# A change to a kernel

A Trainium2 kernel in raw Bass. Each change is traced through the code before it is run; then its result is given, and at the end why.

## The inputs

From the reference program:

~~~python
D_MODEL = 1024
BATCH = 1
SEQ = 128
DEPTH = 2
DEC_BATCH = 1
DEC_SEQ = 256
PAST_LEN = 128
GRID_W = 64
N_MOD = 6
EPS = 1e-6
POOL_WIDTH = 256
POOL_GROUPS = 4
POOL_GROUP_CH = POOL_WIDTH // POOL_GROUPS
POOL_WINDOWS = (2, 4, 8, 16)
SSD_WIDTH = 256
SSD_HEAD_DIM = 64
SSD_HEADS = SSD_WIDTH // SSD_HEAD_DIM
SSD_GROUPS = 2
SSD_STATE = 128
SSD_CONV = 5
SSD_CHUNK = 128
SSD_CONV_CH = SSD_WIDTH + 2 * SSD_GROUPS * SSD_STATE
ATT_HEADS = 4
ATT_HEAD_DIM = 64
ATT_QK = 2 * ATT_HEAD_DIM
ATT_V = 2 * ATT_HEAD_DIM
ATT_WIDTH = ATT_HEADS * ATT_V
Q_BLOCK = 128
ROPE_THETA = 10000.0
MIX_WIDTH = POOL_WIDTH + SSD_WIDTH + ATT_WIDTH
IN_COLS = POOL_WIDTH + SSD_WIDTH + SSD_CONV_CH + 2 * SSD_HEADS + 2 * ATT_HEADS * ATT_QK + ATT_HEADS * ATT_V
PEER_HEADS = 8
PEER_KEYS = 128
PEER_EXPERTS = PEER_KEYS * PEER_KEYS
PEER_TOPK = 16
PEER_QDIM = 256
PEER_HALF = PEER_QDIM // 2
PEER_BLOCK = 128
kernel_name = "hybrid_pool_ssd_diffattn_peer_dit_step"
~~~

The reference program's inputs, by name, type and shape:

~~~text
x_prompt: float32 [1, 128, 1024]
x_sample: float32 [1, 256, 1024]
cache_attn_k: float32 [1, 2, 128, 4, 128]
cache_attn_v: float32 [1, 2, 128, 4, 128]
state_ssd_fwd: float32 [1, 2, 4, 64, 128]
state_ssd_bwd: float32 [1, 2, 4, 64, 128]
c: float32 [1, 1024]
c_ctx: float32 [1024]
mod_w: float32 [2, 1024, 6144]
mod_b: float32 [2, 6144]
norm1_w: float32 [2, 1024]
norm2_w: float32 [2, 1024]
w_in: float32 [2, 1024, 2824]
pool_w: float32 [2, 4, 64, 64]
pool_scale: float32 [2, 256]
ssd_conv_w: float32 [2, 768, 5]
ssd_conv_b: float32 [2, 768]
ssd_A_log: float32 [2, 2, 4]
ssd_dt_bias: float32 [2, 2, 4]
ssd_D: float32 [2, 2, 4]
ssd_norm_w: float32 [2, 256]
attn_lambda: float32 [2, 4, 64]
attn_subln_w: float32 [2, 128]
w_out: float32 [2, 1024, 1024]
peer_wq: float32 [2, 1024, 2048]
peer_keys: float32 [2, 2, 8, 128, 128]
peer_u: float32 [2, 16384, 1024]
peer_v: float32 [2, 16384, 1024]
final_norm_w: float32 [1024]
~~~

## The kernel

This version passes the check below. Parts that the changes do not touch are left out, as marked.

~~~python
from contextlib import ExitStack
import numpy as np
import concourse.bass as bass
from concourse import mybir
ALU = mybir.AluOpType
ACT = mybir.ActivationFunctionType
F32 = mybir.dt.float32
U32 = mybir.dt.uint32
AX_X = mybir.AxisListType.X
P = 128
D = 1024
DB = D // P
# ... lines 13 to 17 left out
CONV_BLOCKS = 6
TAPS = 5
ATT_HEADS = 4
ATT_SCALE = 64 ** -0.5
PEER_HEADS = 8
TOPK = 16
EXPERTS = 128 * 128
PICKS = PEER_HEADS * TOPK
CHUNK = 512
# ... lines 27 to 32 stand in the diff
LAG = 19
GAP = 3
CELLS = ((0, 1, 16), (1, 1, 8), (2, 2, 5), (4, 4, 3), (8, 8, 1))
PACKED = sum(rows * columns for _, rows, columns in CELLS)
NEG = -1e30
RANK = 1024.0
# ... lines 39 to 56 left out
PARTS = ((0, 4), (4, 8))
W_IN = {"pz": (0, 512), "xb0": (512, 512), "xb1": (1024, 264), "q": (1288, 512), "k": (1800, 512), "v": (2312, 512)}
def shape_constants():
    j, i = np.arange(P)[:, None], np.arange(P)[None, :]
    parts = {
        "ident": (j == i).astype(np.float32),
        "tri": np.concatenate([(j <= i), (j >= i)], 1).astype(np.float32),
# ... lines 64 to 90 left out
    lat = np.concatenate(bands[:4], 1).astype(np.float32)
    ctx = np.concatenate(bands[4:], 1).astype(np.float32)
    return where, np.concatenate(list(parts.values()), 1).astype(np.float32), lat, ctx
class Marks:
    def __init__(self, sems, known):
        self.sems, self.known, self.reached, self.total = sems, known, {}, {}
    def mark(self, name, *key, n=1):
        self.total[name] = self.total.get(name, 0) + n
        self.reached[name, *key] = self.total[name]
        return self.sems[name], n
    def after(self, name, *key):
        if not self.known:
            return self.sems[name], 1
# ... lines 104 to 110 stand in the diff
    jobs, events = known or ({}, {})
    stack = ExitStack()
    with stack:
        def sb(name, cols, dt=F32, rows=P):
            return stack.enter_context(nc.sbuf_tensor(name, [rows, cols], dt))
        sems = {n: stack.enter_context(nc.semaphore(n)) for n in EVENTS}
        for n in range(BANKS):
            sems["psum_full", n] = stack.enter_context(nc.semaphore(f"psum_full{n}"))
            sems["psum_taken", n] = stack.enter_context(nc.semaphore(f"psum_taken{n}"))
# ... lines 120 to 123 left out
        M = Marks(sems, events)
        mark, after = M.mark, M.after
# ... lines 126 to 135 left out
        work = sb("work", 18220)
# ... lines 137 to 153 left out
        ident, ones = c("ident"), c("ones")
        tri = [c("tri", 0, P), c("tri", P, P)]
        mask = [c("mask", 0, P), c("mask", P, P)]
        def region(at, n):
            return work[:, at:at + n]
# ... lines 159 to 162 left out
        def latent_layout():
# ... lines 164 to 167 left out
            L.pz = [region(3072 + t * 512, 512) for t in range(2)]
            L.xraw, L.decay = blocks_of(4096, 6, 260), region(4096, 1024)
            L.conv = blocks_of(5656, 6, 256)
            L.nat = [region(7192 + t * 512, 512) for t in range(2)]
# ... lines 172 to 175 left out
            L.wT = [region(12312 + a * 384, 384) for a in range(2)]
            L.v_cached = region(13592, 512)
            L.rope_tmp = region(14104, 1024)
            L.mixed, L.xw = region(14104, 512), region(14616, 512)
            L.enter0, L.enter1 = region(15640, 512), region(16152, 512)
# ... lines 181 to 187 stand in the diff
            L.cand = region(14872, PEER_HEADS * PACKED)
            L.packed_p, L.place, L.passed = (region(15360 + i * PICKS, PICKS) for i in range(3))
            L.hot = [region(0, 2048), region(2048, 2048)]
            L.top_v = region(16920, 256)
            L.top_i = region(17176, 256).bitcast(U32)
# ... lines 193 to 195 left out
            L.half_p = region(17944, 128).bitcast(U32)
            L.half_f = [region(18072, 128), region(16664, 128)]
            return L
        def context_layout(early):
            L = Layout()
# ... lines 201 to 207 stand in the diff
            L.xraw, L.decay = blocks_of(3584, 6, P + 4), region(3584, 1024)
            L.conv = blocks_of(4608, 6, P)
            L.nat = [region(5376, 512)]
            L.qT, L.kT = blocks_of(5888, 4, P), blocks_of(6400, 4, P)
            L.mixed, L.xw = region(6912, 512), region(7424, 512)
            L.y_nat, L.o_nat = [region(7936, 256)], [region(8192, 512)]
# ... lines 214 to 231 left out
        ss = small[:, 16:20]
# ... lines 233 to 235 left out
        e_sum = small[:, 32:40]
        dot2 = small[:, 40:44]
        cumsum = small[:, 44:92]
        conv_w = par[:, 0:30].rearrange("p (b n) -> p b n", b=6)
        columns = par[:, 30:41]
        conv_b, y_w, pool_s, subln = par[:, 30:36], par[:, 36:38], par[:, 38:40], par[:, 40:41]
        dt_bias, a_log, d_skip = par[:, 42:50], par[:, 50:58], par[:, 58:66]
        d_sum, lam = par[:, 66:70], par[:, 70:71]
# ... lines 244 to 247 left out
        dta = par[:, 472:488]
# ... lines 249 to 269 left out
        def bank(*key):
            return psum[number(key) % BANKS]
# ... lines 272 to 274 left out
        def full(*key):
            return sems["psum_full", number(key) % BANKS], number(key) // BANKS + 1
        def take(*key):
            took.append(key)
            return sems["psum_taken", number(key) % BANKS], 1
        def taken(*key):
            return sems["psum_taken", number(key) % BANKS], number(key) // BANKS + 1
# ... lines 282 to 295 left out
        for st in steps:
# ... lines 297 to 383 left out
        def _(sp):
            def load(dst, src, name, *key):
                sp.dma_start(dst, src).then_inc(*mark(name, *key, n=16))
            def load_chunk(*key):
# ... lines 388 to 391 left out
                if kind == "mod":
                    src, at, width = io["mod_w"][key[1]], key[2] * CHUNK, CHUNK
                elif kind in ("wo", "wq"):
                    src, at, width = io["w_out" if kind == "wo" else "peer_wq"][key[1] // 2], key[2] * CHUNK, CHUNK
                else:
                    src, (at, width) = io["w_in"][key[1] // 2], W_IN[kind]
                sp.dma_start(chunk_line(*key), src[:, DB * at:DB * (at + width)]).then_inc(w_landed[w_place[n]], 16)
            def load_params(layer):
                if layer:
                    last = steps[2 * layer - 1]
                    sp.wait_ge(*taken("pm", last.k, 1))
                    sp.wait_ge(*taken("oT", last.k, last.T - 1))
# ... lines 404 to 414 left out
            for st in steps:
# ... lines 416 to 436 left out
                if not st.lat:
                    sp.wait_ge(*taken("k", k, 0))
# ... lines 439 to 441 left out
                if st.lat:
                    sp.wait_ge(*after("picked", k - 1, steps[k - 1].T - 1))
                    sp.wait_ge(*after("states_out", layer))
                    sp.wait_ge(*after("h1", k, st.T - 1))
# ... lines 446 to 449 left out
                    sp.wait_ge(*full("pz", k, st.T - 1))
# ... lines 451 to 453 left out
                else:
                    sp.wait_ge(*taken("v", k, 0))
# ... lines 456 to 464 left out
                if not st.lat:
                    sp.wait_ge(*taken("st", k))
# ... lines 467 to 470 left out
                sp.wait_ge(*full("o", k, st.T - 1, ATT_HEADS - 1))
# ... lines 472 to 519 left out
        def _(pe):
            mm, tr = nc.tensor.matmul, nc.tensor.transpose
# ... lines 522 to 565 left out
            def turn_h(st, which, only=None):
                name = ("hT1", "hT2")[which]
                for t in range(st.T) if only is None else (only,):
                    pe.wait_ge(*after(("h1", "h2")[which], st.k, t))
# ... lines 570 to 587 left out
            def conv_project(st, blocks, key):
                pe.wait_ge(*chunk_landed(*key))
                w = chunk(*key)
                for i, bb in enumerate(blocks):
# ... lines 592 to 595 left out
                    ins.then_inc(*made("xb", st.k, bb))
            def tile_ahead(st):
                widen_first(st)
                turn_h(st, 0, 0)
                pe.wait_ge(*taken("hT1", st.k, 0, 1))
                project(st, "q", CHUNK, only=0)
                project(st, "k", CHUNK, only=0)
            def opening(st):
# ... lines 604 to 610 left out
                pe.wait_ge(*taken("hT1", k, T - 1, 1))
# ... lines 612 to 615 left out
            def dense(st):
                k, T, N = st.k, st.T, st.N
# ... lines 618 to 631 left out
                pe.wait_ge(*after("dta", k))
# ... lines 633 to 638 left out
                for t in range(T):
                    if st.lat:
                        pe.wait_ge(*after("rope", k, t))
                    else:
                        pe.wait_ge(*taken("k", k, t))
# ... lines 644 to 651 left out
                pe.wait_ge(*taken("pz", k, T - 1))
                for pair in range(2):
                    p = job(pe, "pl", k, pair)
                    for r in range(2):
                        g = 2 * pair + r
                        for ti in range(T):
                            ins = mm(p[64 * r:64 * r + 64, 0:N], st.L.pz[ti][:, g * 64:(g + 1) * 64],
                                     st.L.band[:, (g * T + ti) * N:(g * T + ti + 1) * N], start=(ti == 0), stop=(ti == T - 1))
                    ins.then_inc(*made("pl", k, pair))
                for pair in range(2):
                    p = job(pe, "pm", k, pair)
                    pe.wait_ge(*taken("pl", k, pair))
                    for r in range(2):
                        ins = mm(p[64 * r:64 * r + 64, 0:N], pool_w[64 * r:64 * r + 64, pair, :],
                                 st.L.pooledT[64 * r:64 * r + 64, pair, 0:N], start=True, stop=True)
# ... lines 667 to 669 left out
                pe.wait_ge(*after("conv", k))
                for t in range(T):
                    p = job(pe, "xbn", k, t)
                    for b in range(4):
                        ins = tr(p[:, b * P:(b + 1) * P], st.L.conv[:, b, t * P:(t + 1) * P], ident)
                    ins.then_inc(*made("xbn", k, t))
                p = job(pe, "st", k)
                for d in range(2):
                    t = d if st.lat else 0
                    pe.wait_ge(*after("xw", k, d))
                    for g in range(2):
                        o = d * 256 + g * P
                        b_nat = st.L.nat[t][:, 256 + g * P:256 + (g + 1) * P]
                        x_w = st.L.xw[:, o:o + P]
                        ins = mm(p[:, o:o + P], *((b_nat, x_w) if st.lat else (x_w, b_nat)), start=True, stop=True)
                ins.then_inc(*made("st", k))
                yield "xw"
                modulate_at(st, "states")
                modulation_beside(st, "states")
                for t in range(T):
                    yield ("decay", t)
                    if k == 1:
                        add_groups(("next", "last")[t])
                    p = job(pe, "cb", k, t)
                    for g in range(2):
# ... lines 695 to 708 stand in the diff
                        pe.wait_ge(*after("init_in", st.layer))
                        pe.wait_ge(*taken("st", k))
                        for d in range(2):
                            state = st.L.enter0 if d == t else st.L.enter1
                            for g in range(2):
                                o = d * 256 + g * P
                                ins = mm(p[:, o:o + P], st.L.conv[:, 4 + g, t * P:(t + 1) * P], state[:, o:o + P],
# ... lines 716 to 725 stand in the diff
                for t in range(T):
                    p = job(pe, "yT", k, t)
                    pe.wait_ge(*after("y_n", k, t))
                    for b in range(2):
                        ins = tr(p[:, b * P:(b + 1) * P], st.L.y_nat[t][:, b * P:(b + 1) * P], ident)
# ... lines 731 to 733 left out
                def scores_of(t, h):
                    for m in range(2):
                        p = job(pe, "s", k, t, h, m)
                        mm(p[:, 0:st.NK], st.L.qT[64 * m:64 * m + 64, h, t * P:(t + 1) * P], st.L.kT[64 * m:64 * m + 64, h, 0:st.NK],
                           start=True, stop=True).then_inc(*made("s", k, t, h, m))
                def turn_o(t):
                    p = job(pe, "oT", k, t)
                    pe.wait_ge(*after("o_n", k, t))
                    for b in range(4):
                        ins = tr(p[:, b * P:(b + 1) * P], st.L.o_nat[t][:, b * P:(b + 1) * P], ident)
                    ins.then_inc(*made("oT", k, t))
                if st.lat:
# ... lines 746 to 748 left out
                for i, (t, h) in enumerate(heads):
# ... lines 750 to 752 left out
                    for kt in range(st.NK // P):
                        ins = tr(p[:, kt * P:(kt + 1) * P], st.L.prob[i % 2][0][:, kt * P:(kt + 1) * P], ident)
                    ins.then_inc(*made("wT", k, t, h))
                    p = job(pe, "o", k, t, h)
                    pe.wait_ge(*taken("wT", k, t, h))
                    for kt in range(st.NK // P):
                        v = st.L.v_nat[kt] if kt < T else st.L.v_cached
                        ins = mm(p[:, 0:P], st.L.wT[i % 2][:, kt * P:(kt + 1) * P], v[:, h * P:(h + 1) * P],
# ... lines 761 to 772 left out
                pe.wait_ge(*taken("oT", k, T - 1))
# ... lines 774 to 784 left out
                pe.wait_ge(*taken("hT2", k, T - 1, 1))
# ... lines 786 to 793 left out
                for b in range(16):
# ... lines 795 to 801 left out
                    if k == 0 and b == 7:
                        pe.wait_ge(*taken("pq", k, 7))
# ... lines 804 to 808 left out
                pe.wait_ge(*taken("pq", k, 15))
# ... lines 810 to 819 left out
            def gather(kind, k, t, i):
                if kind == "s" and t == 0 and i == PICKS // SHARE - 1:
                    pe.wait_ge(*taken("modr", "last"))
# ... lines 823 to 834 left out
                for half in range(2):
                    for j in range(4):
                        at = (r + j) % SHARE * QUAD
                        ins = mm(acc[half][QUAD * j:QUAD * (j + 1), :], w[:, at:at + QUAD],
# ... lines 839 to 843 left out
        def _(act):
            A = nc.scalar.activation
            def copy_sum(name):
                members = MOD_SUMS[name]
                if name != "first":
                    act.wait_ge(*full("modr", list(MOD_SUMS)[list(MOD_SUMS).index(name) - 1]))
                act.wait_ge(*after("mod_used", *members[-1]))
                A(mod_part[name], acc[members[0][0]][:, :], ACT.Copy).then_inc(*mark("mod_copied", name))
            def widen(st, vec, name, dst):
                for half in range(2):
                    act.wait_ge(*full(name, st.k, vec, half))
                    ins = A(dst[:, half * CHUNK:(half + 1) * CHUNK], bank(name, st.k, vec, half)[:, :], ACT.Copy)
                    ins.then_inc(*take(name, st.k, vec, half))
# ... lines 857 to 861 left out
            def widen_second(st):
# ... lines 863 to 865 left out
                act.wait_ge(*after("h1", st.k, st.T - 1))
                widen(st, 4, "mod_a", mod_a)
                widen(st, 3, "mod_b", mod_b)
            def modulation_first():
                copy_sum("first")
# ... lines 871 to 876 stand in the diff
                        if st.k == 0:
                            act.wait_ge(*after("x_in", 2))
                        elif st.k == 1:
                            act.wait_ge(*after("x_in", 1))
                        else:
# ... lines 882 to 885 left out
                    A(hn[st.X + t][:, :], x[st.X + t][:, :], ACT.Square, accum_out=ss[:, col:col + 1])\
                        .then_inc(*mark("ss", st.k, which, t))
            def turn_h(st, which, only=None):
                name = ("hT1", "hT2")[which]
                for t in range(st.T) if only is None else (only,):
                    for half in range(2):
                        carry(st.L.hT[which][:, 4 * half:4 * half + 4, t * P:(t + 1) * P],
                              bank(name, st.k, t, half)[:, :].rearrange("p (b n) -> p b n", b=4), name, st.k, t, half)
            def tile_ahead(st):
# ... lines 895 to 898 left out
                for name, where_to in (("q", 0), ("k", 512)):
                    carry(st.L.qk[0][:, where_to:where_to + 512], bank(name, st.k, 0)[:, :], name, st.k, 0)
            def opening(st):
# ... lines 902 to 908 left out
                if k and st.lat:
                    act.wait_ge(*after("newv", st.layer))
                for name, where_to in (("q", 0), ("k", 512)):
                    for t in (1,) if st.ahead else range(T):
                        carry(st.L.qk[t][:, where_to:where_to + 512], bank(name, k, t)[:, :], name, k, t)
                    yield ("in", where_to // 512)
            def dense(st):
                k, T, N = st.k, st.T, st.N
                for t in range(T):
                    carry(st.L.v_nat[t], bank("v", k, t)[:, :], "v", k, t)
                yield ("in", 2)
# ... lines 920 to 929 stand in the diff
                    act.wait_ge(*after("par_in", st.layer))
                    A(a_log, a_log, ACT.Exp).then_inc(*mark("par_ready", st.layer))
                    act.wait_ge(*after("par_lam", st.layer))
                    A(dot2[:, 0:2], dot2[:, 0:2], ACT.Exp).then_inc(*mark("lam", st.layer))
                act.wait_ge(*after("dt_abs", k))
                A(dt_u[:, 0:8 * T], dt_u[:, 0:8 * T], ACT.Exp, scale=-1.0).then_inc(*mark("dt_exp", k))
                act.wait_ge(*after("dt_sum", k))
                A(dt_u[:, 32:32 + 8 * T], dt_u[:, 16:16 + 8 * T], ACT.Ln).then_inc(*mark("dt_ln", k))
                yield "dt"
                for t in range(T):
                    carry(st.L.pz[t], bank("pz", k, t)[:, :], "pz", k, t)
                yield ("in", 5)
                act.wait_ge(*after("nacs", k))
                A(cumsum[:, 0:24 * T], cumsum[:, 0:24 * T], ACT.Exp).then_inc(*mark("decays", k))
                for t in range(T):
                    for side, dst in enumerate((st.L.qT, st.L.kT)):
                        carry(dst[:, :, t * P:(t + 1) * P],
                              bank("qkT", k, t, side)[:, :].rearrange("p (h n) -> p h n", h=4), "qkT", k, t, side)
                yield "conv"
                for pair in range(2):
                    carry(st.L.pooledT[:, pair, 0:N], bank("pl", k, pair)[:, 0:N], "pl", k, pair)
                if not st.lat:
                    act.wait_ge(*after("newk", st.layer))
                for pair in range(2):
                    carry(st.L.catT[:, pair, 0:N], bank("pm", k, pair)[:, 0:N], "pm", k, pair, scale=pool_s[:, pair:pair + 1])
                act.wait_ge(*after("conv_sum", k))
                A(st.L.conv[:, :, 0:N], st.L.conv[:, :, 0:N], ACT.Silu).then_inc(*mark("conv", k))
                for t in range(T):
                    A(st.L.pz[t][:, 256:512], st.L.pz[t][:, 256:512], ACT.Silu).then_inc(*mark("silu_z", k, t))
                for t in range(T):
                    carry(st.L.nat[t], bank("xbn", k, t)[:, :], "xbn", k, t)
                yield "xw"
                if not st.lat:
                    carry(st.L.enter0, bank("st", k)[:, :], "st", k)
                for t in range(T):
# ... lines 965 to 970 stand in the diff
                            act.wait_ge(*after("M", k, t - 1))
                        for h in range(4):
                            o = (4 * d + h) * P
# ... lines 974 to 979 stand in the diff
                        act.wait_ge(*full("yT", k, t))
                        ins = A(st.L.catT[:, 2 + b, t * P:(t + 1) * P], bank("yT", k, t)[:, b * P:(b + 1) * P], ACT.Copy,
                                scale=y_w[:, b:b + 1])
                    ins.then_inc(*take("yT", k, t))
                yield "y"
                heads = [(t, h) for t in range(T) for h in range(ATT_HEADS)]
                def exps(i):
                    t, h = heads[i]
                    act.wait_ge(*after("mx", k, t, h))
                    for m in range(2):
                        A(st.L.prob[i % 2][m][:, 0:st.NK], bank("s", k, t, h, m)[:, 0:st.NK], ACT.Exp,
                          bias=mx[i % 2][:, m:m + 1], scale=ATT_SCALE,
                          accum_out=sums[i % 2][:, m:m + 1]).then_inc(*take("s", k, t, h, m))
                def turn_o(t):
                    act.wait_ge(*full("oT", k, t))
                    A(st.L.catT[:, 4:8, t * P:(t + 1) * P], bank("oT", k, t)[:, :].rearrange("p (b n) -> p b n", b=4),
                      ACT.Copy, scale=subln_s).then_inc(*take("oT", k, t))
                exps(0)
                exps(1)
                for i, (t, h) in enumerate(heads):
                    yield ("head", i)
                    carry(st.L.wT[i % 2][:, 0:st.NK], bank("wT", k, t, h)[:, 0:st.NK], "wT", k, t, h)
                    carry(st.L.o_nat[t][:, h * P:(h + 1) * P], bank("o", k, t, h)[:, 0:P], "o", k, t, h)
# ... lines 1003 to 1015 left out
                if not st.lat:
                    act.wait_ge(*after("newv", st.layer))
                turn_h(st, 1)
                for b in range(16):
                    carry(st.L.pqT[:, b, 0:N], bank("pq", k, b)[:, 0:N], "pq", k, b)
# ... lines 1021 to 1025 left out
                for t in range(T):
# ... lines 1027 to 1034 left out
                    A(st.L.best_v, st.L.best_v, ACT.Exp).then_inc(*mark("topk_exp", k, t))
                    yield ("exp", t)
            def gather(kind, k, t, i):
# ... lines 1038 to 1045 left out
                A(dots[:, at:at + LOT], dots[:, at:at + LOT], ACT.Gelu_apprx_tanh).then_inc(*mark("gelu", k, t, i))
            act.wait_ge(*after("cond_in"))
            A(cond[:, :], cond[:, :], ACT.Silu).then_inc(*mark("cond_ready"))
            run_beside(steps, plans, modulation_first, opening, tile_ahead, dense, gather)
        @block.vector
        def _(dve):
            V = nc.vector
            done = [0]
            def d(ins):
                done[0] += 1
                ins.then_inc(sems["v_step"], 1)
            def settle():
                dve.wait_ge(sems["v_step"], done[0])
            def inverse_rms(out, sq, n):
# ... lines 1060 to 1067 left out
                scale = 1.0
# ... lines 1069 to 1081 left out
            def add_rows(name):
                layer = MOD_SUMS[name][0][0]
                lane = of_layer(layer)
                dve.wait_ge(*full("modr", name))
                V.tensor_tensor(mod_rows[lane, :], mod_rows[lane, :], bank("modr", name)[lane, :], ALU.add)\
                    .then_inc(*take("modr", name))
                dve.wait_ge(*taken("modr", name))
# ... lines 1089 to 1101 left out
            def modulate(st, which, only=None):
                name = ("h1", "h2")[which]
                for t in range(st.T) if only is None else (only,):
                    dve.wait_ge(*after("ss", st.k, which, t))
# ... lines 1106 to 1108 left out
                    dve.wait_ge(*taken("mod_a", st.k, 4 if which else 1, 1))
                    d(V.scalar_tensor_tensor(h, x[st.X + t][:, :], rstd[:, col:col + 1], mod_a[:, :], ALU.mult, ALU.mult))
                    settle()
                    dve.wait_ge(*taken("mod_b", st.k, 3 if which else 0, 1))
                    V.tensor_tensor(h, h, mod_b[:, :], ALU.add).then_inc(*mark(name, st.k, t))
# ... lines 1114 to 1132 left out
            def choose(st, t, part=None):
                k = st.k
                h0, h1 = (0, PEER_HEADS) if part is None else PARTS[part]
                n, picks = h1 - h0, slice(h0 * TOPK, h1 * TOPK)
                for i in range(h0 // 2, h1 // 2):
                    dve.wait_ge(*taken("ps", k, t, i))
# ... lines 1139 to 1236 left out
            def dense(st):
                k, T, N = st.k, st.T, st.N
                yield ("in", 2)
                if st.lat:
                    for t in range(T):
                        dve.wait_ge(*taken("q", k, t))
                        dve.wait_ge(*taken("k", k, t))
# ... lines 1244 to 1253 left out
                        V.tensor_tensor(st.L.qk[t], st.L.qk[t], st.L.rope_tmp, ALU.add).then_inc(*mark("rope", k, t))
                        dve.wait_ge(*after("rope", k, t))
# ... lines 1256 to 1258 left out
                if st.first:
                    dve.wait_ge(*after("par_in", st.layer))
# ... lines 1261 to 1263 left out
                    V.tensor_tensor_reduce(pr[:, 2, :], pr[:, 2, :], pr[:, 3, :], 1.0, 0.0, ALU.mult, ALU.add, dot2[:, 1:2])\
                        .then_inc(*mark("par_lam", st.layer))
# ... lines 1266 to 1279 left out
                dve.wait_ge(*taken("dt", k, T - 1))
                d(V.tensor_tensor(dv.rearrange("p (t h) -> p t h", h=8), dtraw[:, 0:n].rearrange("p (t h) -> p t h", h=8),
                                  dt_bias.unsqueeze(1).broadcast_to([P, T, 8]), ALU.add))
# ... lines 1283 to 1285 left out
                V.tensor_tensor(u, u, dv, ALU.max).then_inc(*mark("dt_abs", k))
                dve.wait_ge(*after("dt_exp", k))
                V.tensor_scalar(w1, u, 1.0, None, ALU.add).then_inc(*mark("dt_sum", k))
                dve.wait_ge(*after("dt_ln", k))
# ... lines 1290 to 1293 left out
                d(V.tensor_tensor(w1, w1, tmp, ALU.add))
# ... lines 1295 to 1299 left out
                d(V.tensor_tensor(dv, dv, tmp, ALU.add))
                settle()
                d(V.tensor_tensor(ln, ln, w1, ALU.mult))
                settle()
                d(V.tensor_tensor(dv, dv, ln, ALU.add))
                settle()
                V.tensor_tensor(dta[:, 0:n].rearrange("p (t h) -> p t h", h=8), dv.rearrange("p (t h) -> p t h", h=8),
                                a_log.unsqueeze(1).broadcast_to([P, T, 8]), ALU.mult).then_inc(*mark("dta", k))
# ... lines 1308 to 1322 stand in the diff
                dve.wait_ge(*full("cum", k))
                cp = bank("cum", k)[:, 0:24 * T].rearrange("p (t n) -> p t n", t=T)
                cs = cumsum[:, 0:24 * T].rearrange("p (t n) -> p t n", t=T)
                ne = dt_end[:, 0:n].rearrange("p (t n) -> p t n", t=T)
                V.tensor_copy(cs[:, :, 0:16], cp[:, :, 0:16]).then_inc(*take("cum", k))
                dve.wait_ge(*taken("cum", k))
                d(V.tensor_scalar(ne, cs[:, :, 0:8], -1.0, None, ALU.mult))
                V.tensor_tensor(cs[:, :, 16:24], cs[:, :, 8:16], cs[:, :, 0:8], ALU.subtract).then_inc(*mark("nacs", k))
                dve.wait_ge(*after("decays", k))
                d(V.tensor_tensor(dt_tmp[:, 0:n].rearrange("p (t n) -> p t n", t=T), dv.rearrange("p (t n) -> p t n", t=T),
                                  cs[:, :, 16:24], ALU.mult))
                settle()
                yield "conv"
                for s in range(2):
                    t = s if st.lat else 0
                    dve.wait_ge(*taken("xbn", k, t))
                    V.tensor_tensor(st.L.xw[:, s * 256:(s + 1) * 256].rearrange("p (h n) -> p h n", h=4),
                                    st.L.nat[t][:, 0:256].rearrange("p (h n) -> p h n", h=4),
                                    dt_tmp[:, 8 * t + 4 * s:8 * t + 4 * s + 4].unsqueeze(2).broadcast_to([P, 4, 64]),
                                    ALU.mult).then_inc(*mark("xw", k, s))
                if st.lat:
                    dve.wait_ge(*after("init_in", st.layer))
                    for s in range(2):
                        d(V.tensor_tensor(st.L.enter1[:, s * 256:(s + 1) * 256].rearrange("p (h n) -> p h n", h=4),
                                          st.L.enter0[:, s * 256:(s + 1) * 256].rearrange("p (h n) -> p h n", h=4),
                                          cs[:, s, 8 + 4 * s:12 + 4 * s].unsqueeze(2).broadcast_to([P, 4, 64]), ALU.mult))
                    settle()
                    dve.wait_ge(*full("st", k))
                    V.tensor_tensor(st.L.enter1, st.L.enter1, bank("st", k)[:, :], ALU.add).then_inc(*take("st", k))
# ... lines 1352 to 1361 stand in the diff
                    for s in range(2):
                        dve.wait_ge(*taken("seg", k, t, s))
                    dec = st.L.decay.rearrange("p (h n) -> p h n", h=8)
                    d(V.tensor_tensor(dec, dec, dt[:, 8 * t:8 * t + 8].unsqueeze(2).broadcast_to([P, 8, P]), ALU.mult))
                    settle()
                    if t:
                        dve.wait_ge(*full("y", k, t - 1))
                    d(V.tensor_tensor(st.L.mixed, st.L.decay[:, 0:512], st.L.decay[:, 512:1024], ALU.add))
                    settle()
                    dve.wait_ge(*full("cb", k, t))
                    m4 = st.L.mixed.rearrange("p (g r n) -> p g r n", g=2, r=2)
                    cb = bank("cb", k, t)[:, 0:256].rearrange("p (g n) -> p g n", g=2).unsqueeze(2).broadcast_to([P, 2, 2, P])
                    d(V.tensor_tensor(m4, m4, cb, ALU.mult))
# ... lines 1375 to 1401 stand in the diff
                    V.tensor_scalar(st.L.y_nat[t], st.L.y_nat[t], rstd[:, 2:3], None, ALU.mult).then_inc(*mark("y_n", k, t))
                    yield ("seg", t)
                yield "y"
                heads = [(t, h) for t in range(T) for h in range(ATT_HEADS)]
                def row_max(i):
                    t, h = heads[i]
                    for m in range(2):
                        dve.wait_ge(*full("s", k, t, h, m))
                        d(V.reduce_max(mx[i % 2][:, m:m + 1], bank("s", k, t, h, m)[:, 0:st.NK], AX_X))
                    settle()
                    V.tensor_scalar(mx[i % 2], mx[i % 2], -ATT_SCALE, None, ALU.mult).then_inc(*mark("mx", k, t, h))
                def weights_of(i):
                    t, h = heads[i]
                    for m in range(2):
                        dve.wait_ge(*taken("s", k, t, h, m))
# ... lines 1417 to 1423 left out
                    V.scalar_tensor_tensor(p0, p1, sm[:, 1:2], p0, ALU.mult, ALU.add).then_inc(*mark("aw", k, t, h))
# ... lines 1425 to 1427 left out
                for i, (t, h) in enumerate(heads):
# ... lines 1429 to 1435 left out
                    if h == ATT_HEADS - 1:
                        dve.wait_ge(*taken("o", k, t, h))
# ... lines 1438 to 1440 left out
                        d(V.tensor_reduce(ss[:, 0:4], st.L.mixed.rearrange("p (h n) -> p h n", h=4), AX_X, ALU.add))
# ... lines 1442 to 1446 left out
                dve.wait_ge(*taken("mod_g1", k, 2, 1))
                for t in range(T):
                    for cc in range(2):
# ... lines 1450 to 1452 left out
                        dve.wait_ge(*full("wo", k, t, cc))
                        V.tensor_tensor(tmp, bank("wo", k, t, cc)[:, :], g, ALU.mult).then_inc(*take("wo", k, t, cc))
                        dve.wait_ge(*taken("wo", k, t, cc))
                        if cc:
                            V.tensor_tensor(xt, xt, tmp, ALU.add).then_inc(*mark("x_mid", k, t))
# ... lines 1458 to 1484 left out
            def gather(kind, k, t, i):
# ... lines 1486 to 1514 left out
                else:
                    dve.wait_ge(v_used, used_after["v", k, t, PICKS - 1])
                    dve.wait_ge(*taken("mod_g2", k, 5, 1))
# ... lines 1518 to 1688 left out
    for layer in range(DEPTH):
# ... lines 1690 to 1722 left out
def declare(nc, arrays):
    io = {name: nc.dram_tensor(name + "_in", a.shape, F32, kind="ExternalInput").ap() for name, a in arrays.items()}
    for name, shape in OUTPUTS.items():
        io[name] = nc.dram_tensor(name + "_out", shape, F32, kind="ExternalOutput").ap()
# ... lines 1727 to 1741 left out
~~~

## The check

Each version is built for the chip and then run in the instruction-level simulator with its race detector on. The run must end, and the outputs must be finite and agree with the reference within bounds. A version can fail by a data race, a semaphore race, a deadlock, NaN or inf, wrong values, a read of memory that it has not written, or a refusal by the build. The simulator fills memory that was never written with NaN and refuses most reads of bytes that still belong to an earlier tile.

## Change 1, to the kernel above

~~~diff
--- before.py
+++ after.py
@@ -27,6 +27,7 @@
 BANKS = 4
 RING = 10
 UNIT = 4
+OTHER_TAPS = (0, 1, 3, 4)
 LOT = 64
 SHARE = 16
 QUAD = 32
@@ -104,7 +105,7 @@
         return self.sems[name], self.known[name, *key]
 EVENTS = """indexed consts_in x_in cond_in cond_ready par_in par_ready bias_in
 norms_in mod_used mod_copied mod_whole cache_in init_in band_in keys_in newk newv states_out fw_in y_out
-ss h1 rope conv_sum conv dt_abs dt_exp dt_sum dt_ln dta nacs decays rep E M xw enter yo_done silu_z y_n
+ss h1 rope conv_sum conv dt_abs dt_exp dt_sum dt_ln dta nacs decays E M xw yo_scaled dx enter yo_done silu_z y_n
 par_lam lam mx aw o_n h2 x_mid topk_diff topk_exp picked act_done gelu vw acc_free x_new y_ready
 pool_step act_step v_step sums o_done h_kept""".split()
 def build_pass(nc, io, where, known):
@@ -181,7 +182,7 @@
             L.y_nat = [region(16664 + t * 256, 256) for t in range(2)]
             L.o_nat = [region(17176 + t * 512, 512) for t in range(2)]
             L.pooledT = blocks_of(17688, 2, 256)
-            L.dta_rep = region(17176, 1024)
+            L.y_yo, L.y_dx = region(17176, 512), [region(17688 + t * 256, 256) for t in range(2)]
             L.pqT = blocks_of(4096, 16, 256)
             L.keysT = region(10776, 2048)
             L.scores = region(12824, 2048)
@@ -201,7 +202,7 @@
             L.qk = [region(0, 1024)]
             L.catT = blocks_of(0, 8, P)
             L.hT = [blocks_of(1024, 8, P), blocks_of(1024, 8, P)]
-            L.dta_rep = region(1024, 1024)
+            L.y_dx = [region(1024, 256)]
             L.prob = [[region(1024 + (2 * a + m) * P, P) for m in range(2)] for a in range(2)]
             L.wT = [region(1536 + a * P, P) for a in range(2)]
             L.v_nat, L.pz, L.band = [region(2048, 512)], [region(2560, 512)], region(3072, 512)
@@ -695,14 +696,13 @@
                         ins = mm(p[:, g * P:(g + 1) * P], st.L.conv[:, 2 + g, t * P:(t + 1) * P],
                                  st.L.conv[:, 4 + g, t * P:(t + 1) * P], start=True, stop=True)
                     ins.then_inc(*made("cb", k, t))
-                    pe.wait_ge(*after("rep", k, t))
                     for d in range(2):
                         p = job(pe, "seg", k, t, d)
                         mm(p[:, :].rearrange("p (h n) -> p h n", h=4), ident,
                            mask[d].unsqueeze(1).broadcast_to([P, 4, P]), start=True, stop=False)
                         for h in range(4):
-                            ins = mm(p[:, h * P:(h + 1) * P], st.L.dta_rep[:, (4 * d + h) * P:(4 * d + h + 1) * P], tri[d],
-                                     start=False, stop=(h == 3))
+                            of_head = dta[:, 8 * t + 4 * d + h:8 * t + 4 * d + h + 1]
+                            ins = mm(p[:, h * P:(h + 1) * P], of_head.broadcast_to([P, P]), tri[d], start=False, stop=(h == 3))
                         ins.then_inc(*made("seg", k, t, d))
                     if st.lat:
                         p = job(pe, "yo", k, t)
@@ -716,10 +716,16 @@
                                          start=True, stop=True)
                         ins.then_inc(*made("yo", k, t))
                     p = job(pe, "y", k, t)
+                    pe.wait_ge(*after("dx", k, t))
+                    mm(p[:, 0:256], ident, st.L.y_dx[t], start=True, stop=False)
+                    if st.lat:
+                        pe.wait_ge(*after("yo_scaled", k, t))
+                        for d in range(2):
+                            mm(p[:, 0:256], ident, st.L.y_yo[:, d * 256:(d + 1) * 256], start=False, stop=False)
                     pe.wait_ge(*after("M", k, t))
                     for h in range(4):
                         ins = mm(p[:, h * 64:(h + 1) * 64], st.L.mixed[:, h * P:(h + 1) * P], st.L.nat[t][:, h * 64:(h + 1) * 64],
-                                 start=True, stop=True)
+                                 start=False, stop=(h == 3))
                     ins.then_inc(*made("y", k, t))
                     yield ("seg", t)
                 modulate_at(st, "scanned")
@@ -871,6 +877,10 @@
             def carry(dst, src, *key, scale=1.0):
                 act.wait_ge(*full(*key))
                 A(dst, src, ACT.Copy, scale=scale).then_inc(*take(*key))
+            def middle_tap(st, b):
+                act.wait_ge(*full("xb", st.k, b))
+                A(st.L.conv[:, b, 0:st.N], bank("xb", st.k, b)[:, 0:st.N], ACT.Identity, scale=conv_w[:, b, 2:3],
+                  bias=conv_b[:, b:b + 1])
             def square(st, which, only=None):
                 for t in range(st.T) if only is None else (only,):
                     if which == 0:
@@ -920,10 +930,13 @@
                 yield "rope"
                 for t in range(T):
                     carry(dtraw[:, 8 * t:8 * t + 8], bank("dt", k, t)[:, 0:8], "dt", k, t)
+                act.wait_ge(*after("par_in", st.layer))
                 for b in (4, 5):
+                    middle_tap(st, b)
                     carry(st.L.xraw[:, b, 2:2 + N], bank("xb", k, b)[:, 0:N], "xb", k, b)
                 yield ("in", 3)
                 for b in range(4):
+                    middle_tap(st, b)
                     carry(st.L.xraw[:, b, 2:2 + N], bank("xb", k, b)[:, 0:N], "xb", k, b)
                 yield ("in", 4)
                 if st.first:
@@ -965,6 +978,12 @@
                     yield ("decay", t)
                     if k == 1:
                         copy_sum(("next", "last")[t])
+                    if t == 0:
+                        act.wait_ge(*after("par_lam", st.layer))
+                    for h in range(4):
+                        ins = A(st.L.y_dx[t][:, h * 64:(h + 1) * 64], st.L.nat[t][:, h * 64:(h + 1) * 64], ACT.Copy,
+                                scale=d_sum[:, h:h + 1])
+                    ins.then_inc(*mark("dx", k, t))
                     for d in range(2):
                         act.wait_ge(*full("seg", k, t, d))
                         if d == 0 and t:
@@ -974,6 +993,15 @@
                             ins = A(st.L.decay[:, o:o + P], bank("seg", k, t, d)[:, h * P:(h + 1) * P], ACT.Exp,
                                     bias=dt_end[:, 8 * t + 4 * d + h:8 * t + 4 * d + h + 1])
                         ins.then_inc(*take("seg", k, t, d))
+                    if st.lat:
+                        act.wait_ge(*full("yo", k, t))
+                        if t:
+                            act.wait_ge(*full("y", k, t - 1))
+                        for i in range(8):
+                            ins = A(st.L.y_yo[:, i * 64:(i + 1) * 64], bank("yo", k, t)[:, i * 64:(i + 1) * 64], ACT.Copy,
+                                    scale=cumsum[:, 24 * t + i:24 * t + i + 1])
+                        ins.then_inc(*take("yo", k, t))
+                        A(e_sum[:, 0:1], e_sum[:, 0:1], ACT.Copy).then_inc(*mark("yo_scaled", k, t))
                     yield ("seg", t)
                 for t in range(T):
                     for b in range(2):
@@ -1308,15 +1336,14 @@
                 for b in range(CONV_BLOCKS):
                     dve.wait_ge(*taken("xb", k, b))
                 settle()
-                for j in range(TAPS):
+                for j in OTHER_TAPS:
                     for b in range(CONV_BLOCKS):
                         o, src, w = st.L.conv[:, b, 0:N], st.L.xraw[:, b, j:j + N], conv_w[:, b, j:j + 1]
-                        if j == 0:
-                            d(V.tensor_scalar(o, src, w, conv_b[:, b:b + 1], ALU.mult, ALU.add))
-                        elif j == TAPS - 1 and b == CONV_BLOCKS - 1:
-                            V.scalar_tensor_tensor(o, src, w, o, ALU.mult, ALU.add).then_inc(*mark("conv_sum", k))
+                        ins = V.scalar_tensor_tensor(o, src, w, o, ALU.mult, ALU.add)
+                        if j == OTHER_TAPS[-1] and b == CONV_BLOCKS - 1:
+                            ins.then_inc(*mark("conv_sum", k))
                         else:
-                            d(V.scalar_tensor_tensor(o, src, w, o, ALU.mult, ALU.add))
+                            d(ins)
                     settle()
                 yield "dt"
                 yield ("in", 5)
@@ -1352,10 +1379,6 @@
                     dve.wait_ge(*taken("st", k))
                 yield "xw"
                 for t in range(T):
-                    if t:
-                        dve.wait_ge(*full("seg", k, t - 1, 1))
-                    V.tensor_copy(st.L.dta_rep.rearrange("p (h n) -> p h n", h=8),
-                                  dta[:, 8 * t:8 * t + 8].unsqueeze(2).broadcast_to([P, 8, P])).then_inc(*mark("rep", k, t))
                     yield ("decay", t)
                     if k == 1:
                         add_rows(("next", "last")[t])
@@ -1375,27 +1398,11 @@
                     settle()
                     V.memset(dot2[:, 2:3], 0.0).then_inc(*take("cb", k, t))
                     V.memset(dot2[:, 3:4], 0.0).then_inc(*mark("M", k, t))
-                    y3 = st.L.y_nat[t].rearrange("p (h n) -> p h n", h=4)
-                    d(V.tensor_tensor(y3, st.L.nat[t][:, 0:256].rearrange("p (h n) -> p h n", h=4),
-                                      d_sum.unsqueeze(2).broadcast_to([P, 4, 64]), ALU.mult))
-                    settle()
-                    if st.lat:
-                        dve.wait_ge(*full("yo", k, t))
-                        V.tensor_tensor(st.L.decay[:, 0:512].rearrange("p (h n) -> p h n", h=8),
-                                        bank("yo", k, t)[:, :].rearrange("p (h n) -> p h n", h=8),
-                                        cs[:, t, 0:8].unsqueeze(2).broadcast_to([P, 8, 64]), ALU.mult)\
-                            .then_inc(*take("yo", k, t))
-                        dve.wait_ge(*taken("yo", k, t))
-                        d(V.tensor_tensor(st.L.y_nat[t], st.L.y_nat[t], st.L.decay[:, 0:256], ALU.add))
-                        settle()
-                        d(V.tensor_tensor(st.L.y_nat[t], st.L.y_nat[t], st.L.decay[:, 256:512], ALU.add))
-                        settle()
+                    dve.wait_ge(*after("silu_z", k, t))
                     dve.wait_ge(*full("y", k, t))
-                    V.tensor_tensor(st.L.y_nat[t], st.L.y_nat[t], bank("y", k, t)[:, 0:256], ALU.add).then_inc(*take("y", k, t))
+                    V.tensor_tensor(st.L.y_nat[t], bank("y", k, t)[:, 0:256], st.L.pz[t][:, 256:512], ALU.mult)\
+                        .then_inc(*take("y", k, t))
                     dve.wait_ge(*taken("y", k, t))
-                    dve.wait_ge(*after("silu_z", k, t))
-                    d(V.tensor_tensor(st.L.y_nat[t], st.L.y_nat[t], st.L.pz[t][:, 256:512], ALU.mult))
-                    settle()
                     d(V.tensor_tensor_reduce(st.L.pz[t][:, 256:512], st.L.y_nat[t], st.L.y_nat[t], 1.0, 0.0, ALU.mult, ALU.add, ss[:, 2:3]))
                     settle()
                     inverse_rms(rstd[:, 2:3], ss[:, 2:3], 256)
~~~

### Trace

1. The diff, hunk by hunk.
- `OTHER_TAPS = (0, 1, 3, 4)` is a new constant.
- Events: `rep` and `E` go; `yo_scaled` and `dx` arrive.
- Latent layout: `dta_rep` (17176, 1024) becomes `y_yo` 17176..17688 and `y_dx` 17688..17944, 17944..18200.
- Context layout: `dta_rep` (1024, 1024) becomes `y_dx` 1024..1280.
- PE `seg`: the stationary operand is a broadcast column of `dta`; the `rep` wait goes.
- PE `y`: identity matmuls of `y_dx` and, for latent steps, `y_yo` precede the head matmuls in one group.
- ACT `middle_tap`: writes `conv` from bank `xb`, after a `par_in` wait.
- ACT: scales `nat[t]` into `y_dx[t]`, scales bank `yo` into `y_yo`, and self-copies `e_sum[:, 0:1]`.
- DVE: four taps; the `rep` copy goes; the y chain shrinks to one PSUM multiply by `pz`.

2. Do the tap values still add up? The old loop took `xraw[:, b, j:j + N]` for j = 0..4 with the bias at j = 0. The carry puts the bank at `xraw[:, b, 2:2 + N]`, so j = 2 reads exactly the bank. `ACT.Identity` with scale `conv_w[:, b, 2:3]` and bias `conv_b` gives that product plus bias. DVE then adds 0, 1, 3 and 4. The `conv_sum` mark falls at j = 4, b = 5, a single increment. Values agree.

3. Is `conv` written before DVE updates it? For each b, `middle_tap` precedes the carry whose `take` fills `taken("xb", k, b)`, and DVE waits for all six. The Trainium skill (PSUM page) gives the ScalarE queue as strict FIFO, and the printed decay loop likewise marks only the last of its activations. Parameters: `act.wait_ge(*after("par_in", st.layer))` stands before the first tap. The layer-1 parameter load waits for `taken("oT", ...)`, an ACT increment issued later than the layer-0 taps. The region holds other tensors in earlier steps; the lines ordering every such tenant are partly left out.

4. Is the `dta` stationary operand legal and ready? `of_head` is [128, 1] broadcast to [128, 128], partition dimension first and free step 0, fp32 in SBUF. The largest index is 8 + 4 + 3 = 15 of 16 columns. Every stationary column equals the head's `dta`, just as in the copied `dta_rep`. PE has already passed `after("dta", k)`. `start` covers all 512 columns through the mask, then four adding matmuls follow. This closes.

5. What did `rep` protect besides its copy? At t = 1 it held `seg` behind DVE's use of `decay` for yo. That use is gone. DVE now last reads `decay` in the add into `mixed`, which is settled before `mark("M", k, 0)`, and ACT waits for `M` of t - 1 before `seg` is exponentiated. At t = 0, `decay` overlies `xraw` (4096 onward), but ACT passed `after("conv_sum", k)` before its SiLU. `mixed` keeps the wait on `full("y", k, t - 1)`. These accesses are ordered.

6. Do the banks or waits form a cycle? Number the latent jobs of t = 0: cb n, seg n+1 and n+2, yo n+3, y n+4. With four banks, y follows cb, which DVE takes just before `M`. The next cb, seg, seg follow seg, seg, yo, all taken by ACT. yo at t = 1 (n+8) follows y (n+4), taken by DVE after `silu_z`. ACT scales yo after both `seg` takes, needing only `full("yo")` and the previous y. PE needs `dx`, `yo_scaled` and `M`, and each comes from work already enabled. No cycle.

7. Does the y group accumulate correctly? The `y_dx` matmul has `start=True` over columns 0..255, so `has_written` is set there. Two `y_yo` matmuls add columns 0..255 and 256..511, the two directions. Heads add into 64-column slices with `start=False`, and only the last stops. The result is d_sum·x + both yo terms + the scan, the old sum. DVE multiplies one PSUM input by one SBUF input, which is legal.

8. Are the new buffers free? Latent `y_dx` covers `pooledT` (17688..18200); ACT passed `full("pm", ...)`, so PE has read it. `y_yo` is reused at t = 1 behind `full("y", k, 0)`. Context `y_dx` lies on `prob`, which is written after `full("yT", ...)`, and on `hT`, whose projections precede the `full("pz")` waits. `o_nat` comes after y. These close. Maximum 18200 is inside `work`.

9. Is `d_sum` ready on ACT? The line that writes it is left out. The `par_lam` mark may precede or follow it, but ACT also passed `after("nacs", k)`, a much later DVE increment. `cumsum` was exponentiated under `decays`, and DVE and PE work lies between.

10. Is the `e_sum` self-copy safe? Its writer is in left-out lines, so initialisation at k = 1 is not shown. Between the two self-copies, ACT waits for `full("y", k, 0)`, which follows `yo_scaled` of t = 0. That pair is ordered.

11. Who orders the new read of `nat[t]` on ACT? The writer is ACT itself: `carry(st.L.nat[t], bank("xbn", k, t)[:, :], ...)`. The reader is `A(st.L.y_dx[t][...], st.L.nat[t][...], ACT.Copy, scale=d_sum...)`.
- Context, t = 0: `carry(st.L.enter0, bank("st", k)...)` intervenes. `full("st")` follows PE's wait for `xw`, and DVE's `xw` follows `taken("xbn")`. Ordered.
- Latent, t = 1: ACT has waited for `full("yo", k, 0)`; PE issued that after `taken("st", k)`, which DVE signals after both `xw`. Ordered.
- Latent, t = 0: after the write of `nat[0]` comes the carry of `nat[1]`, waiting only for `full("xbn", k, 1)`. The context-only `enter0` carry is skipped. Then `copy_sum` runs only for k = 1, and the new wait is `par_lam`, long past. No printed ACT wait depends on `taken("xbn", k, 0)`.

12. Can `full("xbn", k, 1)` supply that order? Its PE transposes read `conv` and write another bank; bank reuse there concerns a job four earlier, not xbn 0. At k = 3 `copy_sum` does not help. A gather placed beside the step could carry an order back from DVE, but its waits and placement are left out.

13. Does queue order suffice? The Trainium skill (VectorE page) says a same-engine read after write needs a semaphore, and reports a stale ScalarE result read by the next operation; it also says one intervening DVE operation removed its measured case. FIFO issue is therefore not a stated visibility guarantee here. This kernel settles even six operations apart in the tap loop, waits on its own `taken("cum")` and `taken("y")`, and owns an `act_step` semaphore. The read of `nat[0]`, one activation behind its write, is bare.

14. Weighing. Arithmetic, PSUM grouping, bank rotation and the reused regions hold. The first fault expected is the latent t = 0 read of `nat[0]` by ACT with no wait on ACT's own write, a data race under the detector. A pass remains possible if the detector counts ACT program order or a left-out gather wait orders the pair; values would then be right. The forecast is a data race.

Verdict before the run: it fails with a data race (chance of passing: 42 in 100).

### Result

The version failed with a data race.

~~~text
RaceCondition: Single-core race (core 0)
READ(work) without proper synchronization with prior op WRITE(work) which is Activation instruction #150, but this READ is only synchronized with Activation instructions through #147.
Prior Instruction I-11632 : ACT Activation wait:S[psum_full1]>=29 out=[dt.float32@work_set+7192:[[18220, 128], [1, 512]]] in=[dt.float32@psum1_set:[[512, 128], [1, 512]], 0, 1, 0] func=ActivationFunctionType.Copy  update:S[psum_taken1]++1
Current Instruction I-11639 : ACT Activation wait:S[par_lam]>=1 out=[dt.float32@work_set+17688:[[18220, 128], [1, 64]]] in=[dt.float32@work_set+7192:[[18220, 128], [1, 64]], 0, dt.float32@par_set+66:[[520, 128], [1, 1]], 0] func=ActivationFunctionType.Copy 
~~~

## Trying a fix

Step 11 found it. Activation #150 writes `nat[0]` (work+7192) from the `xbn` bank; the `y_dx` activation rereads 7192 behind `par_lam`, which reaches #147 only. ACT must first wait for its own `taken("xbn", k, t)`, placed per tile to cover `nat[1]` directly.

~~~diff
--- before.py
+++ after.py
@@ -981,4 +981,5 @@
                     if t == 0:
                         act.wait_ge(*after("par_lam", st.layer))
+                    act.wait_ge(*taken("xbn", k, t))
                     for h in range(4):
                         ins = A(st.L.y_dx[t][:, h * 64:(h + 1) * 64], st.L.nat[t][:, h * 64:(h + 1) * 64], ACT.Copy,
~~~

The wait counts the increment that the writing activation itself carries, so the reread follows the write. That increment stands earlier in the same queue, so no cycle appears; later increments of the same bank follow PE's own wait for it and cannot race. No count or space changes. The remaining risk is a hidden second fault: the `e_sum` self-copy, whose writer is left out, or the regions in steps k = 2 and 3. Chance of passing: 80 in 100.

The patched version passed the check.

The pass confirms that waiting on `taken("xbn", k, t)` cures the race, though the patched version was not run on a chip. The change stays whole; ACT gives up running ahead of its own `nat` write. Two statements need care. "`par_lam`, which reaches #147 only" is false: the message gives #147 as the reach of all the read's synchronisation. PE's wait before bank reuse rests on the left-out `job`, so it is only likely.

## Why change 1 failed

The deciding rule is the detector's, seen in its message: a read needs synchronisation that covers the write, even when both run on one engine. Before the change DVE read `nat[t]`, for `xw` and again for the `d_sum` product, and its `dve.wait_ge(*taken("xbn", k, t))` came first.

The chip's fate is open. The Trainium skill (VectorE page) reports a stale ScalarE accumulator output used as the next operation's `scale`, but one intervening DVE operation removed the hazard in its measurements. Here other activations intervene, so this is not the measured case.

The trace in hindsight. Steps 11 to 13 decided it, naming the exact pair: `nat[0]`, latent, t = 0.

Step 13 says "one activation behind its write". At k = 1, where the fault fired, both the `nat[1]` carry and `copy_sum("next")` lie between by the printed lines.

Step 12 dismissed `copy_sum` only for k = 3 and left gather waits open as unprinted. The message settles both for k = 1: nothing ordered the pair.

Step 1 is wrong on one point: it says that the event `E` goes. The diff removes only `rep`; `E` stands in both lists. Nothing later in the trace rests on that slip.

Step 6 leaves out the `modr` jobs. At k = 1 PE calls `add_groups` before each `cb`, and DVE's `bank("modr", name)` draws on the same four banks. The body of `add_groups` is left out, but most likely a `modr` job stands between `y` of t = 0 and `cb` of t = 1, so the pairs that step 6 lists from the next `cb` on do not hold for k = 1. The patched version passed, so its conclusion that there is no cycle stands.

Steps 3, 9 and 10 rested partly on left-out lines. The patched version keeps the `e_sum` self-copy and passed, so step 10's doubt about its initialisation brought no failure in the check. The `cumsum` read of step 9 also stands unchanged in it.

To carry over. When work moves from one engine to another that itself wrote the operand, look in every branch for a wait that orders the read after that write, directly or through another engine. Here the context branch had one and the latent branch at t = 0 had none; the old reader's wait does not move with the work.
